# A change to a kernel

A Trainium2 kernel in raw Bass. Each change is traced through the code before it is run; then its result is given, and at the end why.

## The inputs

From the reference program:

~~~python
D_MODEL = 2048
BATCH = 1
SEQ = 256
DEPTH = 1
HEAD_DIM = 128
N_HEADS = D_MODEL // HEAD_DIM
N_FOX_HEADS = N_HEADS // 2
N_NSA_HEADS = N_HEADS - N_FOX_HEADS
NSA_GROUP = 4
NSA_KV_HEADS = N_NSA_HEADS // NSA_GROUP
D_MIX = (N_FOX_HEADS + N_NSA_HEADS) * HEAD_DIM
CMP_BLOCK = 32
CMP_STRIDE = 16
SLC_BLOCK = 64
SLC_TOPK = 16
WINDOW = 512
Q_BLOCK = 128
D_FF = -(-8 * D_MODEL // (3 * 256)) * 256
RMS_EPS = 1e-6
NEG_INF = -1e30
FORCE_SCORE = 1e9
FOX_W = N_FOX_HEADS * HEAD_DIM
NSA_W = N_NSA_HEADS * HEAD_DIM
KV_W = NSA_KV_HEADS * HEAD_DIM
IN_SPLITS = (FOX_W, FOX_W, FOX_W, N_FOX_HEADS, NSA_W, KV_W, KV_W, KV_W, KV_W, KV_W, KV_W, 3 * N_NSA_HEADS)
IN_WIDTH = sum(IN_SPLITS)
N_ATTN_HEADS = 8
ATTN_WIDTH = N_ATTN_HEADS * HEAD_DIM
N_CONV_GROUPS = 8
CONV_CH = N_CONV_GROUPS * HEAD_DIM
MIX_WIDTH = ATTN_WIDTH + CONV_CH
IN_COLS = 3 * ATTN_WIDTH + 2 * CONV_CH
CONV_K = 31
MOBA_BLOCK = 256
MOBA_TOPK = 3
Q_CHUNK = 128
N_MOD = 6
LN_EPS = 1e-5
NEG_INF_2 = -1e30
def setup_inputs(seed=0):
    out = dict(first_inputs(seed))
    for name, value in second_inputs(seed + 1).items():
        if name != "x":
            out[name + "_2"] = value
    return out
def setup_inputs(seed=0):
    import zlib
    import numpy as np
    out = dict(_drawn_inputs(seed))
    spreads = {}
    factors = {'attn_norm': 4.545,
     'fox_q_norm': 8.0,
     'fox_k_norm': 8.0,
     'nsa_q_norm': 8.0,
     'cmp_k_norm': 8.0,
     'slc_k_norm': 8.0,
     'win_k_norm': 8.0,
     'cmp_pos_k': 28.553,
     'cmp_pos_v': 7.786,
     'ffn_norm': 3.858,
     'mix_pre_g_2': 8.0,
     'mix_post_g_2': 181.127,
     'conv_b_2': 57.04,
     'conv_ln_g_2': 171.843,
     'conv_ln_b_2': 179.377,
     'ffn_pre_g_2': 182.105,
     'ffn_post_g_2': 200.0}
    for name, (base, spread) in spreads.items():
        noise = np.random.default_rng([zlib.crc32(name.encode()), seed]).standard_normal(out[name].shape)
        drawn = base * np.exp(spread * noise) if base else spread * noise
        out[name] = __import__('jax').numpy.asarray(drawn.astype(out[name].dtype))
    for name, factor in factors.items():
        out[name] = (out[name] * factor).astype(out[name].dtype)
    return out
~~~

## The kernel

This version passes the check below. Parts that the changes do not touch are left out, as marked.

~~~python
def build_two_blocks(nc, io, out):
# ... lines 2 to 7 stand in the diff
    AX = mybir.AxisListType
    P = 128
    T, D = io["x"].shape[1], io["x"].shape[2]
    TT = T // P
    KD = D // P
    FF = io["w_gate"].shape[2]
    HD = io["fox_q_norm"].shape[1]
# ... lines 15 to 19 left out
    KPU = 2
    NU = KD // KPU
# ... lines 22 to 25 left out
    CONV_K, CONV_CH = io["conv_w_2"].shape[1], io["conv_w_2"].shape[2]
# ... lines 27 to 59 left out
    S_IN1 = []
    prev = None
    for n0, cons in IN1:
        S_IN1.append(chunk("w_in", n0, "act", prev))
# ... lines 64 to 95 left out
    def ffn(tag, dst, ada_list, f, prev=None):
# ... lines 97 to 101 left out
        for g, n in enumerate(groups):
# ... lines 103 to 145 left out
            for p in range(2):
                a = [None, None]
                if al:
                    k_, c_, d_ = al.pop(0)
                    a = ada_pair(k_, c_, d_)
                for h in range(2):
                    m = 2 * p + h
                    steps.append(chunk("w_down" + tag, m * CW, "mid", prev, k0=4 * done, nu=kc // KPU, ada=a[h],
# ... lines 154 to 171 left out
    S_IN2 = []
# ... lines 173 to 183 left out
    for i, (n0, cons) in enumerate(IN2):
# ... lines 185 to 199 left out
        S_IN2.append(chunk("w_in_2", n0, "act", prev, conv=cv, products=prods))
# ... lines 201 to 204 left out
    S_FFN2, LAST_FFN2 = ffn("_2", "y", [None] + [("row2", 5 * D + q * CW, q * CW) for q in range(4)], 1)
    ROW_AT = {}
    for s_ in S_OUT1 + S_OUT2 + S_FFN2:
        for trip in range(s_.get("loop", 1)):
            for c_ in s_.get("body", [s_]):
                a_ = c_["ada"]
                if a_ and a_["half"] == 1:
                    ROW_AT[a_["row"] + trip] = a_["A"] + 8 * trip + 4
    assert sorted(ROW_AT) == list(range(n_row[0]))
    C_IN1 = len(S_IN1)
    LAST_C = {"in1": C_IN1, "out1": S_OUT1[-1]["C"] + 1, "ffn1": S_FFN1[-1]["C"] + 1,
              "in2": S_IN2[-1]["C"] + 1, "out2": S_OUT2[-1]["C"] + 1, "ffn2": S_FFN2[-1]["C"] + 1}
    LAST_U = {"ffn1": S_FFN1[-1]["U"] + S_FFN1[-1]["nu"], "ffn2": S_FFN2[-1]["U"] + S_FFN2[-1]["nu"], "in1": U_CMP, "out2": S_OUT2[-1]["U"] + NU, "in2": S_IN2[-1]["U"] + NU}
# ... lines 218 to 224 stand in the diff
    SQUARES += [(4, t, q) for t in range(TT) for q in range(2)]
    SQUARES += [(5, t, q) for q in range(D // CW) for t in range(TT)]
    SQ_AT = {key: n + 1 for n, key in enumerate(SQUARES)}
    TURNS = [c for _, c in IN1 if c[0] != "value"] + [c for _, c in IN2 if c[0] not in ("value", "keep_a")]
    NORMED = [c for _, c in IN1 if c[0] in ("normed", "kv")]
    consumer_of = {}
    def note(steps, last):
        for s in steps:
            for trip in range(s.get("loop", 1)):
                for c in s.get("body", [s]):
# ... lines 235 to 239 left out
    note(S_IN1, LAST1)
    note(S_OUT1, LAST_OUT1)
    note(S_FFN1, LAST_FFN1)
    note(S_IN2, LAST2)
    note(S_OUT2, LAST_OUT2)
    note(S_FFN2, LAST_FFN2)
    READ, n_free = {}, [0, 0]
    for C in range(len(consumer_of)):
# ... lines 248 to 266 left out
    with top:
# ... lines 268 to 276 left out
        x_res = sb("x_res", [P, TT, D])
# ... lines 278 to 296 left out
        raw = sb("raw", [P, RAW_SLOTS, KPU, CW])
        w_hi = sb("w_hi", [P, SPLIT_SLOTS, KPU, CW], F32R)
        w_lo = sb("w_lo", [P, SPLIT_SLOTS, KPU, CW], F32R)
        ysb = sb("ysb", [P, TT, CW])
        zsb = sb("zsb", [P, TT, CW])
# ... lines 302 to 308 left out
        norm_scale = sb("norm_scale", [P, 4, KD])
        norm_shift = sb("norm_shift", [P, 4, KD])
# ... lines 311 to 323 left out
        act_hi = sb("act_hi", [P, KD, T], F32R, right, "right")
# ... lines 325 to 405 left out
        bank = [top.enter_context(nc.psum_tensor(f"bank{i}", [P, CW], F32)) for i in range(8)]
        def acc(C):
            return [bank[2 * (C % 2)], bank[2 * (C % 2) + 1]]
        TURN = [bank[4], bank[5]]
        MISC = [bank[6], bank[7]]
# ... lines 411 to 423 left out
        xn_ready_a, xn_ready_d, xn_turned, full_ready = (sem("xn_ready_a"), sem("xn_ready_d"), sem("xn_turned"),
                                                         sem("full_ready"))
        y_gated, small_folded = sem("y_gated"), sem("small_folded")
        act_hi_done, act_lo_done = sem("act_hi_done"), sem("act_lo_done")
# ... lines 428 to 460 left out
        diag_made, rs_spread = sem("diag_made"), sem("rs_spread")
# ... lines 462 to 464 left out
        def wait_read(eng, C, r=None):
# ... lines 466 to 515 left out
        def _(sp):
            sp.dma_start(rows0[0:KD, :], ROWS0[0][0]).then_inc(gain_loaded, 16)
            for i, (n0, n1) in enumerate(zip(X_CUTS, X_CUTS[1:])):
# ... lines 519 to 521 left out
                if i < RAW_SLOTS:
                    sp.dma_start(raw[:, i], W["w_in"][:, KPU * i:KPU * i + KPU, 0:CW]).then_inc(raw_loaded[i], 16)
# ... lines 524 to 539 left out
            def ada_load(c, r, i):
# ... lines 541 to 548 left out
                sp.dma_start(ada_raw[:, unit % 2], W["ada_w_2"][:, k:k + KPU, bass.ds(n0, CW)]).then_inc(
# ... lines 550 to 554 left out
            def load(c, r):
                for u in range(c["nu"]):
# ... lines 557 to 562 left out
                    sp.dma_start(raw[:, R % RAW_SLOTS], W[c["w"]][:, k:k + KPU, bass.ds(n0, CW)]).then_inc(
# ... lines 564 to 580 left out
            for u in range(RAW_SLOTS):
                slot_free(c0["R"] + u, None, 0)
                sp.dma_start(raw[:, (c0["R"] + u) % RAW_SLOTS],
                             W["w_out"][:, KPU * u:KPU * u + KPU, 0:CW]).then_inc(
                    raw_loaded[(c0["R"] + u) % RAW_SLOTS], 16)
            def load_out1(c, r):
                if c is c0:
                    sp.wait_ge(scored, FOX_H)
                    for u in range(c["nu"]):
                        R = c["R"] + u
                        if u >= RAW_SLOTS:
                            slot_free(R, r, 0)
                            sp.dma_start(raw[:, R % RAW_SLOTS],
                                         W["w_out"][:, KPU * u:KPU * u + KPU, 0:CW]).then_inc(
# ... lines 595 to 609 left out
            for h in range(2):
                sp.wait_ge(x_out, h + 1)
                sp.dma_start(out[0, 0:P, h * D // 2:(h + 1) * D // 2],
                             x_res[:, 0, h * D // 2:(h + 1) * D // 2]).then_inc(out_stored, 16)
            for n, (c0, c1) in enumerate(((0, 1024), (1024, 1536), (1536, D))):
                sp.wait_ge(x_out, 3 + n)
                sp.dma_start(out[0, P:T, c0:c1], x_res[:, 1, c0:c1]).then_inc(out_stored, 16)
            sp.wait_ge(out_stored, 16 * 5)
        @block.gpsimd
        def _(pool):
            n = [0]
            def link(ins):
                n[0] += 1
                ins.then_inc(chain_p, 1)
                pool.wait_ge(chain_p, n[0])
# ... lines 625 to 630 left out
            pool.memset(norm_shift[:, 0:2, :], 0.0).then_inc(tables_made, 1)
# ... lines 632 to 693 left out
            for half in range(2):
                pool.wait_ge(turn_out_a, TURNS.index(("glu", half)) + 1)
                pool.wait_ge(turn_out_d, TURNS.index(("glu", half)) + 1)
                for g in [g for g in CONV_POOL if g // 4 == half]:
                    pool.tensor_scalar(convT[:, g, :], uT[:, g, 0:T], conv_w_cols[:, g, 0:1], cols[:, 86 + g:87 + g],
                                       ALU.mult, ALU.add).then_inc(conv_pool, 1)
# ... lines 700 to 715 left out
        def _(pe):
            pe.wait_ge(ident_made, 1)
            pe.wait_ge(gain_loaded, 16)
            pe.transpose(MISC[0][:, 0:KD], rows0[0:KD, :], ident[0:KD, 0:KD]).then_inc(gain_turned, 1)
            def turn_params():
                pe.wait_ge(gain_ready, 1)
                pe.wait_ge(params_loaded, 16 * N_PARAM)
                pe.transpose(MISC[0][:, 0:110], rows0[0:110, :], ident[0:110, 0:110])
                pe.transpose(MISC[0][:, 128:192], rows1[:, :], ident[0:64, 0:64])
                for g in range(CONV_G):
                    ins = pe.transpose(MISC[1][:, 32 * g:32 * g + CONV_K], conv_rows[:, g * P:(g + 1) * P],
                                       ident[0:CONV_K, 0:CONV_K])
                ins.then_inc(cols_turned, 1)
            def turn_x(i):
# ... lines 730 to 734 left out
                if i >= 2:
                    pe.wait_ge(act_hi_done, i - 1)
                    pe.wait_ge(act_lo_done, i - 1)
                for c in range(KPU):
                    k = KPU * j + c
                    for t in range(TT):
                        ins = pe.transpose(TURN[i % 2][:, (c * TT + t) * P:(c * TT + t + 1) * P],
                                           x_res[:, t, k * P:(k + 1) * P], ident[:, :])
                ins.then_inc(xn_turned, 1)
            def early_gemm(c):
                turn_x(0)
                turn_x(1)
# ... lines 747 to 753 stand in the diff
                elif c is S_IN1[3]:
                    gemm(c, r, after=small_gemm)
                elif c is S_IN1[SMALL_OUT + 2]:
                    gemm(c, r, after=lambda u: cum_gemm() if u == 6 else None)
                elif c is S_IN1[-1]:
                    gemm(c, r, after=lambda u: first_scores(0) if u == NU - 2 else None)
                else:
                    gemm(c, r)
            def out1_gemm(c, r):
                if c is S_OUT1[3]:
                    gemm(c, r, after=lambda u: turn_x(NU + u) if u < 6 else None)
                else:
                    gemm(c, r)
            def turn_raw(n, u):
# ... lines 768 to 773 stand in the diff
                        ins = pe.transpose(TURN[i % 2][:, (c * TT + t) * P:(c * TT + t + 1) * P],
                                           x_res[:, t, k * P:(k + 1) * P], ident[:, :])
                ins.then_inc(xn_turned, 1)
            def first_gemm(c, n):
                if n == 2:
# ... lines 779 to 787 stand in the diff
                        turn_raw(n, u + 2)
                gemm(c, None, lambda u: pe.wait_ge(act_hi_done, n * NU + u + 1), after)
            def small_gemm(u):
                if u == 0:
                    pe.wait_ge(ws_split, 1)
                    pe.wait_ge(cols_ready, 2)
                for kk in range(KPU):
                    k = KPU * u + kk
                    st = ws[:, k, :, :].rearrange("p s n -> p (s n)")
                    pe.matmul(MISC[0][0:2 * N_SMALL, 0:T], st, act_hi[:, k, :], start=(k == 0), stop=False)
                    ins = pe.matmul(MISC[0][0:2 * N_SMALL, 0:T], st, act_lo[:, k, :], start=False,
# ... lines 799 to 801 left out
            def cum_gemm():
                pe.wait_ge(spread_made, 1)
                pe.wait_ge(small_out, 1)
                for g in range(2):
                    st = [spread[:, t, g, :, :].rearrange("p a m -> p (a m)") for t in range(TT)]
                    o = MISC[0][:, g * T:(g + 1) * T]
# ... lines 808 to 811 left out
            def small_fold():
                pe.wait_ge(small_folded, 1)
                for t in range(TT):
                    for part in range(2):
                        ins = pe.matmul(MISC[0][:, t * N_SMALL:(t + 1) * N_SMALL],
                                        ysb[0:2 * N_SMALL, 0, t * P:(t + 1) * P],
# ... lines 818 to 820 left out
            def consume(prev, C, r):
                if prev is None or prev[0] in ("value", "keep_a", "add", "gate"):
                    return
                if prev[0] == "up":
# ... lines 825 to 828 left out
                    for t in range(TT):
                        for c in range(HPC):
                            ins = pe.transpose(TURN[t][:, c * P:(c + 1) * P], zsb[:, t, c * P:(c + 1) * P], ident[:, :])
                        ins.then_inc(h_turned, 1)
                    return
                i = TURNS.index(prev)
# ... lines 835 to 840 left out
                    pe.wait_ge(turn_out_d, i)
                k = NSA_G if prev[0] == "kv" else HPC
                for t in range(TT):
                    for c in range(k):
                        ins = pe.transpose(TURN[t][:, c * P:(c + 1) * P], ysb[:, t, c * P:(c + 1) * P], ident[:, :])
                ins.then_inc(turned, 1)
            def products(c, r, u, tiles):
# ... lines 848 to 854 stand in the diff
                        for t in tiles:
                            ins = pe.matmul(A_[t][:, :], a[:, k, t * P:(t + 1) * P], w[:, s, kk, :],
                                            start=(k == 0 and a is hi and w is w_hi),
                                            stop=(stop and k == KPU * nu - 1))
                    return ins
                pe.wait_ge(hi_done, at(U + 1, r, 2 * nu))
                if n is not None:
# ... lines 862 to 868 stand in the diff
                    for t in tiles:
                        h_, l_ = hi[:, k, t * P:(t + 1) * P], lo[:, k, t * P:(t + 1) * P]
                        pe.matmul(A_[t][:, :], h_, w_hi[:, s, kk, :], start=(k == 0), stop=False)
                        pe.matmul(A_[t][:, :], l_, w_hi[:, s, kk, :], start=False, stop=False)
                pe.wait_ge(lo_done, at(U + 1, r, 2 * nu))
                return part(hi, w_lo, stop=True)
            def gemm(c, r, before=lambda u: None, after=lambda u: None, units=None):
                C, nu = c["C"], c["nu"]
                by_tile = {TAIL["C"]: SPLIT_SLOTS}.get(C, 1) if C in BY_TILE else 0
                for u in units or range(nu):
                    if u == 0:
                        if c is S_OUT1[0] or c is S_OUT2[0]:
                            pe.wait_ge(reduced, 2 * (N_JOB1 if c is S_OUT1[0] else len(JOBS)))
                        if C >= 2:
                            wait_read(pe, C - 2, r)
                    if c.get("first") == "mix1":
                        pe.wait_ge(o_lo, KPU * (u + 1))
                    if c.get("first") == "mix2" and u < NU - CONV_G // KPU:
                        pe.wait_ge(o_lo, N_OUT_1 + KPU * (u + 1))
                    if c.get("first") == "mix2" and u >= NU - CONV_G // KPU:
                        pe.wait_ge(ln_lo, 1 if u < NU - CONV_G // KPU // 2 else 2)
                    if c.get("first") == "ffn":
                        pe.wait_ge(mid_lo_done, 2 * (c["pairs"] - (0 if u >= nu - 2 else 1)))
                    before(u)
                    if u < nu - by_tile:
                        products(c, r, u, range(TT)).then_inc(parts_used, 1)
                    elif u == nu - by_tile:
                        for uu in range(u, nu):
                            ins = products(c, None, uu, [0])
                        ins.then_inc(half_done, 1)
                        for uu in range(u, nu):
                            products(c, None, uu, [1]).then_inc(parts_used, 1)
                    after(u)
                    if u == min(4, nu - 4):
                        consume(c["prev"], C, r)
                    if c is S_IN1[SMALL_OUT] and u == 6:
                        small_fold()
                    if u == 2 and (c is MOD_AT or c is S_IN2[1]):
                        half = 0 if c is MOD_AT else 1
                        w_cols = N_MOD * CW // 32
                        pe.wait_ge(quads_made, 1)
                        pe.wait_ge(cmp_pT_out, 1)
                        pe.wait_ge(ada_cols, (half + 1) * N_MOD)
                        pe.matmul(MISC[0][:, 0:w_cols], quads[:, :], col_part[:, half * w_cols:(half + 1) * w_cols],
                                  start=True, stop=True).then_inc(mods_summed, 1)
# ... lines 914 to 979 left out
            def compressed(i):
                if i == 2:
                    compress(1, (0, 1))
                    pe.wait_ge(kc_n, 1)
                    pe.transpose(MISC[0][:, T:T + 64], kcn[:, :], ident[0:64, 0:64]).then_inc(kc_turned, 1)
# ... lines 985 to 1002 left out
                if i == 10:
                    pe.wait_ge(cmp_p, 1)
                    for hh in range(2):
                        for t in range(TT):
                            src = cmp_prob[:, t * NSA_H + hh * 4:t * NSA_H + hh * 4 + 4, :].rearrange(
                                "p h n -> p (h n)")
                            ins = pe.transpose(MISC[0][:, (hh * TT + t) * P:(hh * TT + t + 1) * P], src, ident[:, :])
                    ins.then_inc(cmp_pT, 1)
                if i in (N_JOB1, N_JOB1 + 1):
                    gemm(S_OUT1[0], None, units=[i - N_JOB1])
# ... lines 1013 to 1015 left out
            gemm(S_OUT1[0], None, units=range(2, NU))
            run(S_OUT1[1:], pe, out1_gemm)
            gemm(S_FFN1[0], None, lambda u: pe.wait_ge(act_lo_done, NU + u + 1),
                 lambda u: turn_x(NU + u + 4) if u in (2, 3) else None)
            run(S_FFN1[1:], pe, gemm)
            first_gemm(S_IN2[0], 2)
            run(S_IN2[1:-1], pe, gemm)
            gemm(S_IN2[-1], None, after=lambda u: first_scores(N_JOB1) if u == NU - 2 else None)
            def mean_sum():
                pe.wait_ge(conv_pool, N_POOL_CONV)
                pe.wait_ge(conv_dve, len(early) + len(late))
                for g in range(CONV_G):
                    ins = pe.matmul(MISC[0][:, 0:T], ones[:, :], convT[:, g, :], start=(g == 0),
                                    stop=(g == CONV_G - 1))
                ins.then_inc(ln_sum, 1)
            def layer_norm(i):
                if i == N_JOB1 + 4:
                    pe.wait_ge(ln_sq, 1)
                    for g in range(CONV_G):
                        ins = pe.matmul(MISC[1][:, 0:T], ones[:, :], conv_sq[:, g, :], start=(g == 0),
                                        stop=(g == CONV_G - 1))
                    ins.then_inc(ln_var, 1)
                if i in (len(JOBS), len(JOBS) + 1):
                    gemm(S_OUT2[0], None, units=[i - len(JOBS)])
# ... lines 1040 to 1042 left out
            gemm(S_OUT2[0], None, units=range(2, NU))
            run(S_OUT2[1:], pe, gemm)
            first_gemm(S_FFN2[0], 3)
            run(S_FFN2[1:], pe, gemm)
        @block.scalar
        def _(act):
            chain = [0]
            def link(ins):
                chain[0] += 1
                ins.then_inc(chain_a, 1)
                act.wait_ge(chain_a, chain[0])
            def square(i, t, q, src):
                unused = zsb[:, 0:2, :].rearrange("p a b -> p (a b)") if i == 4 else ysb[:, 0, :]
# ... lines 1056 to 1059 left out
            def root(i):
                act.wait_ge(ms_ready, i + 1)
                act.activation(std[:, i, :], mean_sq[:, i, :], ACT.Sqrt, bias=consts[:, 0:1],
                               scale=1.0 / D).then_inc(std_ready, 1)
            def last_square(prev, C, t):
# ... lines 1065 to 1071 left out
                else:
                    if t == 0:
                        act.wait_ge(last_added, 1 if dst == "x" else 2)
                    else:
                        wait_read(act, C - 1)
                    d = x_res if dst == "x" else y_acc
                    square(i, t, q, d[:, t, q * CW:(q + 1) * CW])
# ... lines 1079 to 1089 stand in the diff
                for u in range(2, NU):
                    if u + 1 < NU:
                        split(c, None, units=[u + 1])
                    norm_hi(u)
            def tile_hi(i):
                act.wait_ge(xn_turned, i + 1)
                for c in range(KPU):
                    k = KPU * (i % NU) + c
                    ins = act.activation(act_hi[:, k, :], TURN[i % 2][:, c * T:(c + 1) * T], ACT.Copy,
                                         scale=norm_scale[:, i // NU, k:k + 1])
                ins.then_inc(act_hi_done, 1)
            def load_small(part):
                o, n0, n1 = ((o_ff, 0, FOX_H), (o_gt, FOX_H, N_SMALL))[part]
# ... lines 1103 to 1111 stand in the diff
                        load_small(1)
                    if c is S_IN1[0] and u in (5, 7) or c is S_IN1[1] and u in (0, 1):
                        q = {5: 0, 7: 1, 0: 2, 1: 3}[u]
                        act.wait_ge(x_loaded[q + 1], 32)
                        square(0, 0, q, x_res[:, 0, q * CW:(q + 1) * CW])
                    if c is S_IN1[1] and u == 2:
                        root(0)
                        act.wait_ge(rstd_ready, 1)
                    if c is S_IN1[2] and u == 2:
                        act.wait_ge(small_loaded, 32)
                        act.activation(ws[:, :, 0, :], w_small[:, :, :], ACT.Copy).then_inc(ws_split_hi, 1)
                    if c is S_IN1[1] and u == 7:
                        act.wait_ge(cols_ready, 3)
                split(c, r, before, after=after)
            def out1_split(c, r):
                split(c, r, after=lambda u: tile_hi(NU + u - 4) if c is S_OUT1[3] and u >= 4 else None)
            def ffn1_split(c):
                def after(u):
                    if u < 2:
                        tile_hi(NU + u + 4)
                    if u >= 6:
                        tile_hi(NU + u)
# ... lines 1134 to 1136 left out
                split(c, None, after=after)
            def pre(prev, C, r):
# ... lines 1139 to 1142 left out
                if kind == "gate":
# ... lines 1144 to 1146 left out
                    for t in range(TT):
                        g = rstd[:, 1, t:t + 1] if q < FF // CW else 1.0
                        act.activation(ysb[:, t, :], A_[t][:, :], ACT.Silu, scale=g).then_inc(sig_ready, 1)
                elif kind == "add" and prev[4] is not None:
                    _, dst, n, how, i = prev
                    for t in range(TT):
                        if how == "gated_copy":
                            square(i, t, n, A_[t][:, :])
                        else:
                            wait_read(act, C - 1)
                            d = x_res if dst == "x" else y_acc
                            square(i, t, n, d[:, t, n * CW:(n + 1) * CW])
                elif kind == "value":
                    for t in range(TT):
                        ins = act.activation(vals[prev[1]][:, t, prev[2]:prev[2] + HPC, :].rearrange("p h d -> p (h d)"),
                                             A_[t][:, :], ACT.Copy, scale=rstd[:, 0, t:t + 1] if prev[1] == "fv" else 1.0)
# ... lines 1163 to 1171 left out
                elif kind == "glu":
                    for t in range(TT):
                        act.activation(zsb[:, t, :], A_[t][:, :], ACT.Sigmoid).then_inc(glu_sig, 1)
                elif kind == "plain":
                    i = TURNS.index(prev)
                    if i >= 1:
                        act.wait_ge(turned, i)
                    for t in range(TT):
                        ins = act.activation(ysb[:, t, :], A_[t][:, :], ACT.Copy,
                                             scale=rstd[:, 0, t:t + 1] if prev[1] == "kcvc" else 1.0)
                        if t == TT - 1:
                            ins.then_inc(free, 1)
                elif kind in ("normed", "kv"):
                    k = HPC if kind == "normed" else NSA_G
                    m = NORMED.index(prev)
# ... lines 1187 to 1196 left out
                    act.activation(head_std[:, :], head_ss[:, :], ACT.Sqrt, bias=consts[:, 0:1],
                                   scale=1.0 / HD).then_inc(head_std_ready, 1)
            def post(prev, C, r):
                if prev is None or prev[0] in ("value", "keep_a", "add", "gate"):
                    return
                if prev[0] == "up":
                    q = prev[1]
                    k0 = at(prev[2], r, 4)
                    for t in range(TT):
                        act.wait_ge(h_turned, at(2 * q + t + 1, r, 2))
                        act.activation(mid_hi[:, bass.ds(k0, 4), t * P:(t + 1) * P],
                                       TURN[t][:, :].rearrange("p (k t) -> p k t", t=P), ACT.Copy).then_inc(
# ... lines 1209 to 1213 left out
            def product(n):
                k, g = PRODUCTS[n]
                if n == 0 or g // 4 != PRODUCTS[n - 1][1] // 4:
                    act.wait_ge(turn_out_a, TURNS.index(("glu", g // 4)) + 1)
                    act.wait_ge(turn_out_d, TURNS.index(("glu", g // 4)) + 1)
                if n >= N_TMP:
                    act.wait_ge(conv_pool, adds_through(n - N_TMP))
                act.activation(conv_tmp[:, n % N_TMP, :], uT[:, g, k:k + T], ACT.Copy,
                               scale=conv_w_cols[:, g, k:k + 1]).then_inc(conv_prod, 1)
            def split(c, r, before=lambda u: None, units=None, after=lambda u: None):
                prods = list(c.get("products", []))
                for u in units or range(c["nu"]):
# ... lines 1226 to 1240 left out
                    if c is S_IN1[SMALL_OUT + 1] and u == 6:
                        act.wait_ge(lf_d, 1)
                        link(act.activation(lf[:, 2], lf[:, 1], ACT.Exp, scale=-1.0))
                        act.activation(lf[:, 3], lf[:, 2], ACT.Ln, bias=consts[:, 2:3]).then_inc(lf_a, 1)
                        act.activation(gate_e[:, :, :], small[:, :, FOX_H:], ACT.Exp, scale=-1.0).then_inc(gate_exp, 1)
# ... lines 1246 to 1250 left out
            def attend(j0, j1, probT, row_min, row_sum, hook=lambda i: None):
                for i in range(j0, j1 + 3):
                    if i < j1:
                        for t, c0, n in ((0, 0, P), (1, P, T)):
# ... lines 1255 to 1257 left out
                            act.activation(prob_of(i)[:, c0:c0 + n], cost_of(i)[:, c0:c0 + n], ACT.Exp,
                                           bias=row_min[:, i % 2, t:t + 1], scale=-1.0,
# ... lines 1260 to 1276 left out
            def compressed(i):
                if i == 1:
# ... lines 1279 to 1282 left out
                    act.activation(kc_ss[:, 1:2], kc_ss[:, 0:1], ACT.Sqrt, bias=consts[0:64, 0:1],
                                   scale=1.0 / HD).then_inc(kc_std, 1)
                if i == 7:
                    act.wait_ge(cmp_shift, 1)
                    act.activation(cmp_prob[:, :, :], cmp_cost[:, :, :], ACT.Exp, scale=-1.0).then_inc(cmp_exp, 1)
                if i == 11:
                    act.wait_ge(cmp_pT, 1)
                    act.activation(cmp_probT[:, :, :].rearrange("p h t -> p (h t)"), MISC[0][:, :],
# ... lines 1291 to 1298 left out
            split(S_IN2[0], None, units=range(EARLY_HEAD))
# ... lines 1300 to 1302 left out
            first_split(S_IN2[0], 2)
            run(S_IN2[1:], act, split)
            def layer_norm(i):
# ... lines 1306 to 1311 left out
                if i == len(JOBS):
                    act.wait_ge(ln_var, 1)
                    act.activation(conv_rs[:, :], MISC[1][:, 0:T], ACT.Sqrt, bias=consts[:, 1:2],
                                   scale=1.0 / CONV_CH).then_inc(ln_std, 1)
# ... lines 1316 to 1318 left out
            def conv_hi(half):
                g0, g1 = half * CONV_G // 2, (half + 1) * CONV_G // 2
                act.wait_ge(ln_y, half + 1)
                for g in range(g0, g1):
                    act.activation(convT[:, g, :], convT[:, g, :], ACT.Silu, bias=cols[:, 102 + g:103 + g],
                                   scale=cols[:, 94 + g:95 + g]).then_inc(ln_silu, 1)
# ... lines 1325 to 1333 left out
            split(S_FFN2[0], None, units=range(EARLY_HEAD))
# ... lines 1335 to 1337 left out
            for t in range(TT):
                for q in range(2):
                    act.wait_ge(x_new, 2 * t + q + 1)
                    square(4, t, q, x_res[:, t, q * D // 2:(q + 1) * D // 2])
            root(4)
            first_split(S_FFN2[0], 3)
            run(S_FFN2[1:], act, split)
            root_table()
            for t in range(TT):
                last_square(LAST_FFN2, LAST_C["ffn2"], t)
                act.wait_ge(ms_end, t + 1)
                act.activation(std[:, 5, t:t + 1], mean_sq[:, 5, t:t + 1], ACT.Sqrt, bias=consts[:, 0:1],
                               scale=1.0 / D).then_inc(std_end, 1)
        @block.vector
        def _(dve):
            chain = [0]
            def link(ins):
                chain[0] += 1
                ins.then_inc(chain_d, 1)
                dve.wait_ge(chain_d, chain[0])
            def mean_root(i):
                n = 2 if i == 4 else D // CW
                dve.wait_ge(ss_act, SQ_AT[i, 0 if i == 0 else TT - 1, n - 1])
                dve.tensor_reduce(mean_sq[:, i, :], sq_sum[:, i, :, 0:n], AX.X, ALU.add).then_inc(ms_ready, 1)
                dve.wait_ge(std_ready, i + 1)
                dve.reciprocal(rstd[:, i, :], std[:, i, :]).then_inc(rstd_ready, 1)
                dve.wait_ge(rstd_ready, i + 1)
            def first_split(c, n):
                def scale(u):
                    i = n * NU + u
                    dve.wait_ge(xn_turned, i + 1)
                    dve.wait_ge(act_hi_done, i - 1)
# ... lines 1370 to 1375 stand in the diff
                    ins.then_inc(full_ready, 1)
                def low(u):
                    i = n * NU + u
                    dve.wait_ge(full_ready, i - 2 * NU + 1)
                    dve.wait_ge(act_hi_done, i + 1)
                    for cc in range(KPU):
                        k = KPU * u + cc
                        ins = dve.scalar_tensor_tensor(act_lo[:, k, :], zsb[:, i % 2, cc * T:(cc + 1) * T],
                                                       norm_shift[:, n, k:k + 1], act_hi[:, k, :].bitcast(F32),
                                                       ALU.add, ALU.subtract)
                    ins.then_inc(act_lo_done, 1)
                for t in range(TT):
# ... lines 1388 to 1395 stand in the diff
                if n == 2:
                    split(c, None, units=[1])
# ... lines 1398 to 1403 stand in the diff
                        split(c, None, units=[u + 1])
                    low(u)
            def tile_lo(i):
                dve.wait_ge(xn_turned, i + 1)
                dve.wait_ge(act_hi_done, i + 1)
                for c in range(KPU):
                    k = KPU * (i % NU) + c
                    ins = dve.scalar_tensor_tensor(act_lo[:, k, :], TURN[i % 2][:, c * T:(c + 1) * T],
                                                   norm_scale[:, i // NU, k:k + 1], act_hi[:, k, :].bitcast(F32),
                                                   ALU.mult, ALU.subtract)
                ins.then_inc(act_lo_done, 1)
            def gather(u):
                kind, blk, src = ((0, blk_k, "kc"), (1, blk_v, "vc"))[u // 4]
                g, j = u // 2 % 2, u % 2
                n = TURNS.index(("plain", "kcvc", 0)) + 1
                dve.wait_ge(turn_out_a, n)
                dve.wait_ge(turn_out_d, n)
                tok = heads[src][:, g, CMP_STRIDE * j:CMP_STRIDE * (j + N_CMP)].rearrange(
                    "p (n l) -> p l n", l=CMP_STRIDE)
                pc = pos_cols[:, kind * CMP_BLOCK + 16 * j:kind * CMP_BLOCK + 16 * j + 16]
                dve.tensor_tensor(blk[:, 16 * j:16 * j + 16, 32 * g:32 * g + N_CMP], tok,
# ... lines 1425 to 1433 stand in the diff
                        dve.wait_ge(x_loaded[q + 1], 32)
                        link(dve.tensor_tensor_reduce(zsb[:, 1, :], x_q, x_q, 1.0, 0.0, ALU.mult, ALU.add,
                                                      sq_sum[:, 0, 1, q:q + 1]))
                    if c is S_IN1[1] and u == 2:
                        mean_root(0)
                    if c is S_IN1[1] and u == 6:
                        dve.wait_ge(cols_turned, 1)
                        dve.tensor_copy(cols[:, 0:110], MISC[0][:, 0:110]).then_inc(cols_ready, 1)
                        dve.tensor_copy(pos_cols[:, :], MISC[0][:, 128:192])
                        dve.tensor_copy(conv_w_cols[:, :, 0:CONV_K],
                                        MISC[1][:, 0:32 * CONV_G].rearrange("p (g k) -> p g k", k=32)[
                                            :, :, 0:CONV_K]).then_inc(cols_ready, 1)
                        dve.wait_ge(cols_ready, 2)
                        link(dve.tensor_scalar(q_gain[:, 0:1], cols[:, 80:81], -SCALE, None, ALU.mult))
                        link(dve.tensor_scalar(q_gain[:, 1:2], cols[:, 82:83], -SCALE, None, ALU.mult))
                        dve.tensor_copy(norm_scale[:, 1, :], cols[:, KD:2 * KD]).then_inc(cols_ready, 1)
                        dve.wait_ge(cols_ready, 3)
                    if c is S_IN1[2] and u == 2:
# ... lines 1452 to 1455 left out
                    if c is S_IN1[-2]:
                        gather(u)
                    if c is S_IN1[2] and u == 4:
# ... lines 1459 to 1461 left out
                split(c, r, before, after)
            def out1_split(c, r):
                split(c, r, after=lambda u: tile_lo(NU + u - 4) if c is S_OUT1[3] and u >= 4 else None)
            def ffn1_split(c):
                def after(u):
                    if u < 2:
                        tile_lo(NU + u + 4)
                    if u >= 6:
                        tile_lo(NU + u)
                    if u == 5:
                        mean_root(1)
                split(c, None, after=after)
            def pre(prev, C, r):
# ... lines 1475 to 1478 left out
                if kind == "up":
# ... lines 1480 to 1483 left out
                    for t in range(TT):
                        if q < FF // CW:
                            ins = dve.scalar_tensor_tensor(zsb[:, t, :], A_[t][:, :], rstd[:, 1, t:t + 1], ysb[:, t, :],
                                                           ALU.mult, ALU.mult)
                        else:
                            ins = dve.tensor_tensor(zsb[:, t, :], A_[t][:, :], ysb[:, t, :], ALU.mult)
                        ins.then_inc(h_ready, 1)
                    return
                if kind == "add":
                    _, dst, n, how, i = prev
                    d = x_res if dst == "x" else y_acc
                    cols_n = slice(n * CW, (n + 1) * CW)
                    for t in range(TT):
                        o = d[:, t, cols_n]
                        if how == "gated_copy":
                            dve.wait_ge(ss_act, SQ_AT[i, t, n])
                            ins = dve.tensor_tensor(o, A_[t][:, :], gate_row1[:, cols_n], ALU.mult)
# ... lines 1501 to 1506 left out
                    if how == "gated_sum":
                        for t in range(TT):
                            dve.wait_ge(ss_act, SQ_AT[i, t, n])
                            o = d[:, t, cols_n]
                            dve.tensor_tensor(o, o, gate_row2[:, cols_n], ALU.mult).then_inc(y_gated, 1)
# ... lines 1512 to 1530 left out
                elif kind == "glu":
                    i = TURNS.index(prev)
                    dve.wait_ge(turned, i)
                    for t in range(TT):
                        dve.wait_ge(glu_sig, 2 * prev[1] + t + 1)
                        dve.tensor_tensor(ysb[:, t, :], zsb[:, t, :], a_keep[:, t, :], ALU.mult).then_inc(glu_ready, 1)
            def post(prev, C, r):
# ... lines 1538 to 1549 left out
                dve.wait_ge(turned, TURNS.index(prev) + 1)
                keep(dve, prev, 1, lambda o, s, g: dve.tensor_scalar(o, s, g, None, ALU.mult), turn_out_d)
            conv_n, conv_at = [0], {}
            def conv_step(k, g):
                if k == 0:
                    dve.wait_ge(turn_out_a, TURNS.index(("glu", g // 4)) + 1)
                    dve.wait_ge(turn_out_d, TURNS.index(("glu", g // 4)) + 1)
# ... lines 1557 to 1569 left out
            def ada_step(c, r, i):
# ... lines 1571 to 1573 left out
                for kk in range(KPU):
                    k = a["half"] * 8 + 2 * i + kk
                    w = ada_raw[:, unit % 2, kk, :]
                    cc = c_act[:, k:k + 1]
# ... lines 1578 to 1596 left out
            def ada_keep(a, r):
# ... lines 1598 to 1602 left out
                dve.tensor_tensor(o, ada_row[:, :], o, ALU.mult).then_inc(ada_out, 1)
# ... lines 1604 to 1614 left out
            def split(c, r, before=lambda u: None, after=lambda u: None, units=None):
                nu = c["nu"]
                conv = list(c.get("conv", []))
                for u in units or range(nu):
# ... lines 1619 to 1643 left out
                    if c is S_IN1[SMALL_OUT + 1] and u == 3:
                        dve.wait_ge(small_mm, 2)
                        dve.tensor_tensor(small[:, :, :], MISC[0][:, 0:TT * N_SMALL].rearrange("p (t n) -> p t n", t=TT),
                                          rstd[:, 0, :].unsqueeze(2).to_broadcast([P, TT, N_SMALL]),
                                          ALU.mult).then_inc(small_out, 1)
                    if u == 3:
                        pre(c["prev"], c["C"], r)
                    if c is S_IN1[SMALL_OUT] and u == 3:
                        dve.wait_ge(small_mm, 1)
                        dve.tensor_copy(ysb[0:2 * N_SMALL, 0, 0:T], MISC[0][0:2 * N_SMALL, 0:T]).then_inc(
                            small_folded, 1)
                    if c is S_IN1[SMALL_OUT + 1] and u == 3:
# ... lines 1656 to 1658 left out
                        dve.scalar_tensor_tensor(lf[:, 1], lf[:, 0], -1.0, lf[:, 0], ALU.mult, ALU.max).then_inc(lf_d, 1)
                        link(dve.tensor_scalar(lf[:, 4], lf[:, 0], 0.0, None, ALU.min))
                    if c is S_IN1[SMALL_OUT + 3] and u == 1:
                        dve.wait_ge(cum_summed, 1)
                        dve.tensor_copy(cumT[:, :, :].rearrange("p g t -> p (g t)"), MISC[0][:, :]).then_inc(
# ... lines 1664 to 1682 left out
            def attend(j0, j1, row_min, row_sum, row_inv, hook=lambda i: None):
                for i in range(j0, j1 + 4):
# ... lines 1685 to 1699 left out
                    if j0 < i <= j1:
# ... lines 1701 to 1707 left out
                        for t, c0, n in ((0, 0, P), (1, P, T)):
                            dve.tensor_scalar(prob_of(j)[:, c0:c0 + n], prob_of(j)[:, c0:c0 + n],
                                              row_inv[:, j % 2, t:t + 1], None, ALU.mult).then_inc(scaled, 1)
# ... lines 1711 to 1740 left out
            def gated_add():
                for t in range(TT):
                    for h in range(2):
                        cols_h = slice(h * D // 2, (h + 1) * D // 2)
                        dve.scalar_tensor_tensor(x_res[:, t, cols_h], y_acc[:, t, cols_h], rstd[:, 3, t:t + 1],
                                                 x_res[:, t, cols_h], ALU.mult, ALU.add).then_inc(x_new, 1)
                dve.wait_ge(x_new, 2 * TT)
            def gated_out(t, c0, c1):
                dve.scalar_tensor_tensor(x_res[:, t, c0:c1], y_acc[:, t, c0:c1], rstd[:, 5, t:t + 1],
                                         x_res[:, t, c0:c1], ALU.mult, ALU.add).then_inc(x_out, 1)
            dve.wait_ge(gain_turned, 1)
            dve.tensor_copy(norm_scale[:, 0, :], MISC[0][:, 0:KD]).then_inc(gain_ready, 1)
# ... lines 1753 to 1756 left out
            def compressed(i):
                early_split(S_OUT1[0], i, N_JOB1)
                if i == 2:
                    dve.wait_ge(kc_std, 1)
                    link(dve.reciprocal(kc_ss[:, 2:3], kc_ss[:, 1:2]))
                    dve.tensor_scalar(kcn[:, :], MISC[0][0:64, 0:HD], kc_ss[:, 2:3], None, ALU.mult).then_inc(kc_n, 1)
                if i == 3:
                    dve.wait_ge(kc_turned, 1)
                    dve.tensor_scalar(kcmpT[:, :], MISC[0][:, T:T + 64], cols[:, 83:84], None, ALU.mult).then_inc(
                        kc_ready, 1)
                    dve.wait_ge(cmp_used, 8)
                    dve.tensor_copy(vcn[:, :], MISC[1][0:64, 0:HD]).then_inc(vc_n, 1)
                if i == 5:
                    dve.wait_ge(vc_spread, 1)
                    dve.tensor_copy(vcmp[:, :, :], MISC[0][:, 0:NSA_G * HD].rearrange("p (g d) -> p g d", d=HD)).then_inc(
# ... lines 1772 to 1787 left out
                if i == 9:
# ... lines 1789 to 1793 left out
                    dve.tensor_tensor(cmp_prob[:, :, :], cmp_prob[:, :, :],
                                      cmp_min[:, :].unsqueeze(2).to_broadcast([P, TT * NSA_H, 32]),
                                      ALU.mult).then_inc(cmp_p, 1)
# ... lines 1797 to 1809 left out
            def layer_norm(i):
# ... lines 1811 to 1820 left out
                if i == len(JOBS) + 1:
                    dve.wait_ge(ln_d, 2)
                    for half in range(2):
                        part = convT[:, half * CONV_G // 2:(half + 1) * CONV_G // 2, :]
                        dve.tensor_tensor(part, part, conv_rs[:, :].unsqueeze(1).to_broadcast([P, CONV_G // 2, T]),
                                          ALU.mult).then_inc(ln_y, 1)
# ... lines 1827 to 1851 left out
            for t in range(TT):
                last_add(LAST_FFN2, LAST_C["ffn2"], t)
                dve.wait_ge(ss_act, SQ_AT[5, t, 3])
                dve.tensor_tensor(y_acc[:, t, q3], y_acc[:, t, q3], gate_row2[:, q3], ALU.mult).then_inc(y_gated, 1)
# ... lines 1856 to 1888 left out
~~~

## The check

Each version is built for the chip and then run in the instruction-level simulator with its race detector on. The run must end, and the outputs must be finite and agree with the reference within bounds. A version can fail by a data race, a semaphore race, a deadlock, NaN or inf, wrong values, a read of memory that it has not written, or a refusal by the build. The simulator fills memory that was never written with NaN and refuses most reads of bytes that still belong to an earlier tile.

## Change 1, to the kernel above

~~~diff
--- before.py
+++ after.py
@@ -2,6 +2,7 @@
     import concourse.bass as bass
     from concourse import mybir
     from contextlib import ExitStack
+    import itertools
     F32, F32R = mybir.dt.float32, mybir.dt.float32r
     ACT = mybir.ActivationFunctionType
     ALU = mybir.AluOpType
@@ -218,7 +219,7 @@
     TAIL = S_FFN2[-1]
     assert TAIL["ada"] is None and TAIL["first"] is None
     BY_TILE = {S_FFN1[-1]["C"]: 1, S_OUT2[-1]["C"]: 2, TAIL["C"]: 3}
-    HEADS = (S_IN2[0]["C"], S_FFN2[0]["C"])
+    HEADS = {S_IN1[0]["C"]: 0, S_IN2[0]["C"]: 2 * NU, S_FFN2[0]["C"]: 3 * NU}
     EARLY_HEAD = 3
     SQUARES = [(0, 0, q) for q in range(D // CW)]
     SQUARES += [(i, t, q) for i in (1, 2, 3) for q in range(D // CW) for t in range(TT)]
@@ -747,7 +748,7 @@
                 def after(u):
                     if u + 2 < NU:
                         turn_x(u + 2)
-                gemm(c, None, lambda u: pe.wait_ge(act_lo_done, u + 1), after)
+                gemm(c, None, lambda u: pe.wait_ge(act_hi_done, u + 1), after)
             def in1_gemm(c, r):
                 if c is S_IN1[1]:
                     gemm(c, r, after=lambda u: turn_params() if u == 2 else None)
@@ -768,6 +769,8 @@
                 i = n * NU + u
                 if u >= 2:
                     pe.wait_ge(full_ready, i - 2 * NU - 1)
+                if u in (2, 3):
+                    pe.wait_ge(act_hi_done, i - 1)
                 for c in range(KPU):
                     k = KPU * u + c
                     for t in range(TT):
@@ -779,9 +782,14 @@
                     wait_read(pe, S_FFN1[-1]["C"])
                 else:
                     pe.wait_ge(x_new, 2 * TT)
-                turn_raw(n, 0)
-                turn_raw(n, 1)
                 pe.wait_ge(diag_made, n - 1)
+                for u in range(2):
+                    for c_, t in itertools.product(range(KPU), range(TT)):
+                        k = KPU * u + c_
+                        ins = pe.matmul(TURN[u][:, (c_ * TT + t) * P:(c_ * TT + t + 1) * P],
+                                        x_res[:, t, k * P:(k + 1) * P], ysb[:, 1, t * P:(t + 1) * P], start=True,
+                                        stop=True)
+                    ins.then_inc(xn_turned, 1)
                 pe.matmul(MISC[1][:, 0:T], ones[:, :], ysb[:, 1, 0:T], start=True, stop=True).then_inc(rs_spread, 1)
                 def after(u):
                     if u + 2 < NU:
@@ -848,7 +856,7 @@
                 hi, lo = (act_hi, act_lo) if c["st"] == "act" else (mid_hi, mid_lo)
                 A_, nu, U = acc(c["C"]), c["nu"], c["U"] + u
                 s = U % SPLIT_SLOTS
-                n = HEADS.index(c["C"]) + 2 if c["C"] in HEADS else None
+                n = HEADS.get(c["C"])
                 def part(a, w, stop=False):
                     for kk in range(KPU):
                         k = KPU * u + kk
@@ -862,7 +870,7 @@
                     part(hi, w_hi)
                     pe.wait_ge(lo_done, U + 1)
                     part(hi, w_lo)
-                    pe.wait_ge(act_lo_done, n * NU + u + 1)
+                    pe.wait_ge(act_lo_done, n + u + 1)
                     return part(lo, w_hi, stop=True)
                 for kk in range(KPU):
                     k = KPU * u + kk
@@ -1079,11 +1087,18 @@
             def first_split(c, n):
                 def norm_hi(u):
                     i = n * NU + u
-                    act.wait_ge(full_ready, i - 2 * NU + 1)
+                    if u < 2:
+                        act.wait_ge(xn_turned, i + 1)
+                    else:
+                        act.wait_ge(full_ready, i - 2 * NU + 1)
                     for cc in range(KPU):
                         k = KPU * u + cc
-                        ins = act.activation(act_hi[:, k, :], zsb[:, i % 2, cc * T:(cc + 1) * T], ACT.Identity,
-                                             bias=norm_shift[:, n, k:k + 1])
+                        if u < 2:
+                            ins = act.activation(act_hi[:, k, :], TURN[i % 2][:, cc * T:(cc + 1) * T], ACT.Identity,
+                                                 bias=norm_shift[:, n, k:k + 1], scale=norm_scale[:, n, k:k + 1])
+                        else:
+                            ins = act.activation(act_hi[:, k, :], zsb[:, i % 2, cc * T:(cc + 1) * T], ACT.Identity,
+                                                 bias=norm_shift[:, n, k:k + 1])
                     ins.then_inc(act_hi_done, 1)
                 norm_hi(0)
                 norm_hi(1)
@@ -1103,9 +1118,11 @@
                 act.dma_start(w_small[:, :, n0:n1], W["w_in"][:, :, o:o + n1 - n0]).then_inc(small_loaded, 16)
             def in1_split(c, r):
                 def before(u):
-                    if c is S_IN1[0]:
+                    if c is S_IN1[0] and u > 0:
                         tile_hi(u)
                 def after(u):
+                    if c is S_IN1[0] and u == 0:
+                        tile_hi(u)
                     if c is S_IN1[0] and u == 6:
                         load_small(0)
                     if c is S_IN1[1] and u == 5:
@@ -1370,6 +1387,11 @@
                     dve.wait_ge(act_lo_done, i - 1)
                     for cc in range(KPU):
                         k = KPU * u + cc
+                        if u < 2:
+                            ins = dve.tensor_scalar(zsb[:, i % 2, cc * T:(cc + 1) * T],
+                                                    TURN[i % 2][:, cc * T:(cc + 1) * T], norm_scale[:, n, k:k + 1],
+                                                    None, ALU.mult)
+                            continue
                         ins = dve.scalar_tensor_tensor(zsb[:, i % 2, cc * T:(cc + 1) * T],
                                                        TURN[i % 2][:, cc * T:(cc + 1) * T], norm_scale[:, n, k:k + 1],
                                                        ysb[:, 1, T:2 * T], ALU.mult, ALU.mult)
@@ -1388,8 +1410,6 @@
                     ins = dve.tensor_scalar(ysb[:, 1, t * P:(t + 1) * P], ident[:, :],
                                             rstd[:, 2 if n == 2 else 4, t:t + 1], None, ALU.mult)
                 ins.then_inc(diag_made, 1)
-                dve.wait_ge(rs_spread, n - 1)
-                link(dve.tensor_copy(ysb[:, 1, T:2 * T], MISC[1][:, 0:T]))
                 scale(0)
                 scale(1)
                 low(0)
@@ -1398,6 +1418,8 @@
                 low(1)
                 if n == 2:
                     split(c, None, units=[2])
+                dve.wait_ge(rs_spread, n - 1)
+                link(dve.tensor_copy(ysb[:, 1, T:2 * T], MISC[1][:, 0:T]))
                 for u in range(2, NU):
                     scale(u)
                     if u + 1 < NU:
@@ -1425,9 +1447,11 @@
                                   pc.unsqueeze(2).to_broadcast([P, 16, N_CMP]), ALU.add).then_inc(blk_ready, 1)
             def in1_split(c, r):
                 def before(u):
-                    if c is S_IN1[0]:
+                    if c is S_IN1[0] and u > 0:
                         tile_lo(u)
                 def after(u):
+                    if c is S_IN1[0] and u == 0:
+                        tile_lo(u)
                     if c is S_IN1[0] and u in (5, 7) or c is S_IN1[1] and u in (0, 1):
                         q = {5: 0, 7: 1, 0: 2, 1: 3}[u]
                         x_q = x_res[:, 1, q * CW:(q + 1) * CW]
~~~

### Trace

1. The hunks in order:
 - Import: `itertools`, used only for the new PE loop.
 - `HEADS`: becomes a dict from C to an `act_lo_done` base, 0, 2·NU, 3·NU; `S_IN1[0]` joins.
 - `early_gemm`: its wait moves from `act_lo_done` to `act_hi_done`.
 - `turn_raw`: adds an `act_hi_done` wait for u = 2, 3.
 - `first_gemm`: the two raw transposes become fp32 matmuls of `x_res` with the diagonal in `ysb[:, 1, 0:T]`, into TURN[0], TURN[1], after `diag_made`.
 - `products`: `HEADS.get` and base `n + u + 1`.
 - ACT `norm_hi`: u < 2 reads TURN with `norm_scale` and `norm_shift`, on `xn_turned`.
 - ACT `in1_split`: `tile_hi(0)` moves after the unit 0 split.
 - DVE `scale`: u < 2 is a `tensor_scalar` from TURN into zsb.
 - DVE `first_split`: the MISC[1] to `ysb[:, 1, T:2T]` copy moves below `low(1)`.
 - DVE `in1_split`: `tile_lo(0)` moves after the unit 0 split.

2. `HEADS`. With D = 2048, KD = 16, NU = 8, T = 256. For `S_IN2[0]` the old value was n = 2 and target `2*8+u+1`; the new base 16 gives the same. For `S_FFN2[0]` it is 24+u+1. For `S_IN1[0]` the base is 0, and `if n is not None:` accepts 0. A test for truth would have dropped it, but that is not the test used.

3. First input GEMM. Is `act_lo` read early now that the gate is `act_hi_done, u + 1`? The branch runs `part(hi, w_hi)`, waits `lo_done`, runs `part(hi, w_lo)`, waits `act_lo_done, n + u + 1`, then runs `part(lo, w_hi, stop=True)`. At u = 0 that needs 1, at u = 4 it needs 5, at u = 7 it needs 8. `start` is set only for k = 0 with hi and w_hi, and `stop` only at the last k of the lo part. The group is closed correctly.

4. Does the moved `tile_hi(0)` and `tile_lo(0)` deadlock? PE issues `turn_x(0)`, `turn_x(1)`, then unit 0 waits `act_hi_done >= 1`. ACT splits raw unit 0, then runs `tile_hi(0)`; neither needs the GEMM. DVE splits unit 0, then `tile_lo(0)` waits `act_hi_done >= 1`. PE `turn_x(2)` follows unit 0 and waits for 1 on both semaphores, which are reached. ACT `tile_hi(1)` needs only `xn_turned >= 2`, already issued. At the last trip `turn_x(7)` is issued after u = 5, and waits for 6, met by tile 5. No cycle.

5. New matmuls. `out = lhsT.T @ rhs` with lhsT = `x_res[:, t, k*P:(k+1)*P]` [tokens, 128] and rhs the diagonal [tokens, 128] gives x transposed, each token column times its rstd. The column slot is (c_·2+t)·128, up to 512, one bank. Each matmul is its own group with `start=True, stop=True`, so clearing the bank's bits harms no partial sum. Operands are fp32 in SBUF, output fp32 in PSUM: legal. The diagonal is written by DVE before `diag_made`, and PE waits `n - 1` before the matmuls: 1 for n = 2, 2 for n = 3. `xn_turned` rises once per u, as before.

6. Does DVE scale twice? For u < 2 the added branch multiplies only by `norm_scale`, and `continue` skips the rs factor, already in TURN. ACT forms TURN·scale + shift, DVE low forms zsb + shift − act_hi. For u >= 2 the raw transpose is multiplied by `ysb[:, 1, T:2*T]`, filled by the moved, linked copy before `scale(2)`. Values agree.

7. Is MISC[1] overwritten before the delayed copy? After `rs_spread`, PE runs units 0 and 1 and raw transposes into TURN. Unit 2 needs `act_hi_done` 2·8+3, hence `full_ready` 3, hence `scale(2)`, which follows the copy. The printed extra matmul of `S_IN2[1]` goes to MISC[0] and comes later. Closed.

8. Deadlock in `first_split`, n = 2. `scale(0)` waits `xn_turned` 17, `act_hi_done` 15 and `act_lo_done` 15, all reachable. `norm_hi(0)` waits `xn_turned` 17. `low(0)` waits `full_ready` 1 and `act_hi_done` 17. PE `turn_raw(2)` after unit 0 waits `full_ready` 1 and `act_hi_done` 17; u = 3 waits 2 and 18. `scale(2)` waits `xn_turned` 19. PE needs only `low(0)`, `low(1)` and early weight splits, which precede the moved copy. No cycle.

9. TURN reuse. At u = 2 PE overwrites TURN[0], now read by ACT as well as DVE; `act_hi_done >= 17` covers ACT's read and `full_ready >= 1` DVE's. At u = 4 only DVE read the bank at u = 2, and `full_ready >= 3` covers it. Write after read is closed.

10. ACT's new read of `norm_scale[:, n]`, with `norm_shift[:, n]`, no longer follows `full_ready`. The writers of slots 2 and 3 are left out. If they are earlier DVE instructions, the path DVE → `diag_made` → PE → `xn_turned` → ACT still orders them. Nothing printed contradicts that.

11. ACT against DVE on TURN. ACT's `norm_hi(0)` waits `xn_turned, 17` and reads TURN[0] columns 0:256 and 256:512 on all partitions. DVE's `scale(0)` waits the same 17, and its other waits, `act_hi_done` and `act_lo_done`, both `i - 1` = 15, were met by the previous stage. Is one reader held behind the other? `norm_hi` no longer waits `full_ready`, and `scale` would need `act_hi_done` 17, which it does not ask. For u = 1 the values are 18 and 16: again both are released by the same PE increment. Nothing orders the two reads of bank 4, nor of bank 5.

12. Does a pair of reads matter? The Trainium skill's PSUM page states that two engines on the same bank and quadrant at once raise a collision, ScalarE read with VectorE read included, and that colliding readers get wrong data. Other printed pairs are ordered: `tile_lo` waits `act_hi_done, i + 1`; the `gated_copy` add waits `ss_act` before reading the accumulator that ACT squares, though that wait may serve buffer release too. Before the change, ACT read zsb here, so only DVE touched TURN. The new pair is unordered at both n = 2 and n = 3.

13. Weighing. Counts, values and deadlock checks close. The remaining fault is the simultaneous ACT and DVE read of TURN[0] and TURN[1] for u < 2, first met at n = 2. Whether the race detector counts two reads as a bank conflict is not settled by the printed lines; if it does not, the version should pass. The forecast is an unordered PSUM bank conflict, held with moderate confidence.

Verdict before the run: it fails with a data race (chance of passing: 47 in 100).

### Result

The version failed with a data race.

~~~text
PsumBankConflict: PSUM bank conflict (core 0): DVE READ(bank4) and the earlier Activation READ(bank4) both use PSUM bank 4, partitions 0-31, and nothing orders them: the earlier instruction is Activation instruction #673 and engine DVE is only synchronized with Activation instructions through #671.
Prior Instruction I-15092 : ACT Activation out=[dt.float32r@act_hi_set+256:[[4096, 128], [1, 256]]] in=[dt.float32@bank4_set+256:[[512, 128], [1, 256]], dt.float32@norm_shift_set+33:[[64, 128], [1, 1]], dt.float32@norm_scale_set+33:[[64, 128], [1, 1]], 0] func=ActivationFunctionType.Identity  update:S[act_hi_done]++1
Current Instruction I-19390 : DVE TensorScalarPtr wait:S[act_lo_done]>=15 out=[dt.float32@zsb_set:[[1024, 128], [1, 256]]] in=[dt.float32@bank4_set:[[512, 128], [1, 256]], dt.float32@norm_scale_set+32:[[64, 128], [1, 1]]] op0=AluOpType.mult reverse0=False op1=AluOpType.bypass reverse1=False apply_transpose=False is_tensor_scalar_addr=False is_scalar_tensor_tensor=False is_tensor_tensor_scan=False negate_second_output=False 
~~~

## Trying a fix

Step 11 found this. The message's Activation read at `bank4_set+256` is `norm_hi(0)` with cc = 1 (`norm_scale_set+33`), number 673; the DVE read with `norm_scale_set+32` is `scale(0)` with cc = 0, covered only through 671. For u < 2, `scale` must wait for `act_hi_done` i + 1.

~~~diff
--- before.py
+++ after.py
@@ -1384,5 +1384,5 @@
                     i = n * NU + u
                     dve.wait_ge(xn_turned, i + 1)
-                    dve.wait_ge(act_hi_done, i - 1)
+                    dve.wait_ge(act_hi_done, i + 1 if u < 2 else i - 1)
                     dve.wait_ge(act_lo_done, i - 1)
                     for cc in range(KPU):
~~~

The DVE reads of banks 4 and 5 now follow ACT's, at `act_hi_done` 17 and 18, then 25 and 26. No cycle arises: `norm_hi(0)` and `norm_hi(1)` wait only for `xn_turned`, and `low(0)` already needed 17. PE still waits for both readers before rewriting TURN. From u = 2 the old value must stay, since ACT there waits for `full_ready`. The remaining risk is a later fault that this stop hid, in the delayed MISC[1] copy or in left-out lines. Chance of passing: 88 in 100.

The patched version passed the check.

The run confirms that ordering `scale` behind `norm_hi` for u < 2 closes the bank conflict and that the whole check then passes; the patched version was not run on a chip. The patch cures the fault. It gives up the overlap of the two engines' reads within one bank, while `scale(0)` may still run beside `norm_hi(1)`. The rest of the change stays.

## Why change 1 failed

The deciding rule is in the Trainium skill's PSUM page: two engines on one bank and quadrant at once collide, reads against reads included. By that page a chip that overlaps these reads raises an error and mostly returns wrong data.

The waits of DVE `scale` were the same in the passing kernel. There `norm_hi` read zsb after `full_ready`, so DVE alone read TURN at this point.

The trace in hindsight. Step 11 decided it, and step 12 supplied the read-with-read rule; both hold. The first result settles step 13's doubt: the race detector does count two unordered reads of one bank. Step 10 rested on left-out writers of `norm_scale` slots 2 and 3; the patched version passed with ACT's new read of them in place. The failing run named the conflict at n = 2 alone; the same waits served n = 3, and the patched `scale` orders both.

To carry over. When a change lets a second engine read or write a quadrant of a PSUM bank that another engine reads or writes, check that one access waits, directly or through a chain of waits, for the other's completion on this trip: a shared wait on the producer orders neither of two reads against the other.
